# A change to a kernel

A Trainium2 kernel in raw Bass. Each change is traced through the code before it is run; then its result is given, and at the end why.

## The inputs

From the reference program:

~~~python
D_MODEL = 1024
BATCH = 1
SEQ = 512
DEPTH = 1
DEC_BATCH = 8
DEC_SEQ = 8
PAST_LEN = 4096
PAGE_SIZE = 128
ATT_HEADS = 4
ATT_HEAD_DIM = 64
ATT_V_DIM = 2 * ATT_HEAD_DIM
ATT_WIDTH = ATT_HEADS * ATT_V_DIM
SSD_HEADS = 8
SSD_HEAD_DIM = 64
SSD_WIDTH = SSD_HEADS * SSD_HEAD_DIM
SSD_GROUPS = 2
D_STATE = 128
CONV_W = 4
CONV_DIM = SSD_WIDTH + 2 * SSD_GROUPS * D_STATE
SSD_CHUNK = 128
MIX_WIDTH = ATT_WIDTH + SSD_WIDTH
IN_WIDTH = 3 * ATT_WIDTH + SSD_WIDTH + CONV_DIM + SSD_HEADS
SPLITS = [ATT_WIDTH, 2 * ATT_WIDTH, 3 * ATT_WIDTH, 3 * ATT_WIDTH + SSD_WIDTH,
          3 * ATT_WIDTH + SSD_WIDTH + CONV_DIM]
D_FF = 4 * D_MODEL
N_BUCKETS = 32
MAX_DISTANCE = 128
MAX_EXACT = N_BUCKETS // 2
Q_BLOCK = 128
EPS = 1e-6
kernel_name = "hymba_diffattn_ssd_decoder_step"
F32 = jnp.float32
~~~

The reference program's inputs, by name, type and shape:

~~~text
x_prompt: float32 [1, 512, 1024]
x_sample: float32 [8, 8, 1024]
cache_k: float32 [1, 320, 128, 4, 2, 64]
cache_v: float32 [1, 320, 128, 4, 128]
state_conv: float32 [1, 8, 3, 1024]
state_ssm: float32 [1, 8, 8, 64, 128]
page_table: int32 [8, 32]
c_prompt: float32 [1, 1024]
c_sample: float32 [8, 1024]
rel_bias: float32 [32, 4]
w_ada: float32 [1, 1024, 6144]
b_ada: float32 [1, 6144]
g_mix: float32 [1, 1024]
g_ffn: float32 [1, 1024]
w_in: float32 [1, 1024, 3080]
w_out: float32 [1, 1024, 1024]
lam_q1: float32 [1, 64]
lam_k1: float32 [1, 64]
lam_q2: float32 [1, 64]
lam_k2: float32 [1, 64]
subln_g: float32 [1, 128]
conv_w: float32 [1, 4, 1024]
conv_b: float32 [1, 1024]
dt_bias: float32 [1, 8]
a_log: float32 [1, 8]
d_skip: float32 [1, 8]
ssd_norm_g: float32 [1, 512]
w_up: float32 [1, 1024, 4096]
w_down: float32 [1, 4096, 1024]
g_final: float32 [1024]
~~~

## The kernel

This version passes the check below. Parts that the changes do not touch are left out, as marked.

~~~python
from contextlib import ExitStack
import concourse.bass as bass
from concourse import mybir
F32 = mybir.dt.float32
F32R = mybir.dt.float32r
I32 = mybir.dt.int32
ALU = mybir.AluOpType
ACT = mybir.ActivationFunctionType
AX = mybir.AxisListType.X
P = 128
D = 1024
KT = D // P
TP, NB, DT = 512, 8, 8
TS = NB * DT
T = TP + TS
HF = T // 2
MT = TP // P
PAGES, PAGE = 32, 128
H, HD, VD = 4, 64, 128
SH, SP_, NS, GR = 8, 64, 128, 2
# ... lines 21 to 28 left out
IP = 4
SLOTS = 4
SLOT = KT * IT
XPW = 3 + TP + NB * (DT + 3)
C_BADA, C_GMIX, C_GFFN, C_GFIN, C_CB, C_CW, C_SSD, C_SUB = 0, 48, 56, 64, 72, 80, 112, 116
NROW = 117
# ... lines 35 to 38 left out
class Tally:
    def __init__(self, sem):
        self.sem, self.n = sem, 0
    def up(self, ins):
        ins.then_inc(self.sem, 1)
        self.n = self.n + 1
def link(eng, ins, tally):
    tally.up(ins)
    eng.wait_ge(tally.sem, tally.n)
def program(nc, a, o, scratch):
    ctx = ExitStack()
    with ctx:
# ... lines 51 to 53 left out
        def S(name):
            if name not in sems:
                sems[name] = ctx.enter_context(nc.semaphore(name))
            return sems[name]
        SETUP_ACT = {"silu_exp": 1, "alog_exp": 2, "lam_exp": 3}
# ... lines 59 to 65 stand in the diff
            return sb(name, shape), rounded
        ring, ring_r = twin("ring", [P, SLOTS * SLOT])
        xT, xT_r = twin("xT", [P, KT, T])
        hT, hT_r = twin("hT", [P, KT, T])
        mix, mix_r = twin("mix", [P, KT, T])
        cst = sb("cst", [P, K_N])
        cols = sb("cols", [P, NROW])
        mod = sb("mod", [P, 48, 9])
        g1 = sb("g1", [P, KT, 9])
        g2 = sb("g2", [P, KT, 9])
        rs = sb("rs", [P, T])
        cT = sb("cT", [P, KT, 9])
        small = sb("small", [P, 64])
        rows = sb("rows", [P, 3, T])
        ptab = rows[32:33, :, :].rearrange("p r t -> p (r t)")[:, 0:NB * PAGES].bitcast(I32)
        tok = sb("tok", [P, 5, 3, SH])
        dec = sb("dec", [P, SH, MT + NB])
        arena, arena_r = twin("arena", [P, 27230])
        def at(off, *shape, parts=P, of=arena):
            n = 1
            for s in shape:
                n *= s
            v = of[0:parts, off:off + n]
            if len(shape) == 2:
                v = v.rearrange("p (a b) -> p a b", b=shape[1])
            if len(shape) == 3:
                v = v.rearrange("p (a b c) -> p a b c", b=shape[1], c=shape[2])
            if len(shape) == 4:
                v = v.rearrange("p (a b c d) -> p a b c d", b=shape[1], c=shape[2], d=shape[3])
            return v
        def at_r(off, *shape):
            return at(off, *shape, of=arena_r)
        kT = at(0, H, T)
        vtk = at(2304, 5, H * VD)
# ... lines 100 to 102 left out
        xp = at(8448, 8, XPW)
        qT = at(13272, H, TP)
        TMP = 15320
        xtok = at(TMP, 5, D)
# ... lines 107 to 126 left out
        xdt = at(TMP, 5, SH * SP_)
        xw = at(TMP + 2560, 5, SH * SP_)
# ... lines 129 to 136 stand in the diff
        xws = xw[0:TS, MT, :]
# ... lines 138 to 144 left out
        qcur = at(DEC + 13440, H, 32)
# ... lines 146 to 156 stand in the diff
        wdth, wdtl = at_r(TMP + 11440, KT, SH), at_r(TMP + 9856, KT, SH)
        mh, ml = hT_r, mix_r
        odt = at(14000, 2, H * TS)
        ytok = at(0, 2, D)
# ... lines 161 to 166 stand in the diff
        n_in = 12
        N_ADA1, N_ADA2 = 8, 16
        I_IN = N_ADA1
# ... lines 170 to 175 left out
        I_LAST = I_LOOP + 16 * (NB - 1)
        I_OUT = I_LAST + 8
        I_UP = I_OUT + 4
# ... lines 179 to 193 left out
        def split_high(act, n, i=0, step=0):
            arrived(act, n, i, step)
            if n >= I_OUT + 2 or I_IN + 2 <= n < I_OUT:
                act.wait_ge(S("ring_used"), i * step + (n - 1))
            nc.scalar.activation(high(n), slot(n), ACT.Copy).then_inc(S("w_high"), 1)
        def split_low(v, n, i=0, step=0):
            v.wait_ge(S("w_high"), i * step + (split(n) + 1))
            nc.vector.tensor_tensor(slot_r(n), slot(n), high(n), ALU.subtract).then_inc(S("w_low"), 1)
# ... lines 202 to 325 left out
        by_dve = [sum(1 for kind, _ in tiles[:n] if kind not in "v") for n in range(len(tiles) + 1)]
# ... lines 327 to 330 left out
                tile_sign.append(("ring_used", I_IN + first[kind] + (t // 5 if kind == "v" else t // 2) + 1))
# ... lines 332 to 335 left out
        def _(pool):
# ... lines 337 to 362 left out
            pool.wait_ge(S("ssm_ready"), 1)
# ... lines 364 to 369 stand in the diff
            with pool.Fori(0, NB - 1) as i:
                pool.wait_ge(S("s_ps"), i * 8 + 8)
                pool.wait_ge(S("q_ready"), i + 1)
# ... lines 373 to 402 stand in the diff
# ... lines 403 to 421 left out
# ... lines 422 to 429 stand in the diff
# ... lines 430 to 450 left out
            def dense(bp, bs, w, c0, m, fs, hi, lo, start=True, stop=True):
                for j, f in enumerate(fs):
                    for k, (a_, b_) in enumerate(((w[0], hi), (w[0], lo), (w[1], hi))):
                        s = start and j == 0 and k == 0
                        e = stop and j == len(fs) - 1 and k == 2
                        mm(bp[0:m, 0:HF], a_[:, j, c0:c0 + m], b_[:, f, 0:HF], start=s, stop=e)
                        ins = mm(bs[0:m, 0:HF], a_[:, j, c0:c0 + m], b_[:, f, HF:T], start=s, stop=e)
                return ins
# ... lines 459 to 470 left out
            def conv_ends():
                pe.wait_ge(S("ends_ready"), 8)
                for c in range(8):
                    ins = tr(bk[c // 4][0:27, (c % 4) * P:(c % 4 + 1) * P], gc[:, c, :], ident)
# ... lines 475 to 485 stand in the diff
                    k = I_IN + first["v"] + half
# ... lines 487 to 506 left out
            pe.wait_ge(S("ip_act"), len(tiles))
# ... lines 508 to 609 left out
            def ssd_y(h):
                t, r = h // 2, h % 2
                pe.wait_ge(S("g_ready"), h + 1)
                if r == 0 and t >= 2:
                    pe.wait_ge(S("y_sb"), t - 1)
# ... lines 615 to 629 stand in the diff
                ins = tr(bk[3][:, t * P:(t + 1) * P], prev[:, MT - 1, t * P:(t + 1) * P], ident)
# ... lines 631 to 641 left out
# ... lines 642 to 650 stand in the diff
                    mm(bk[2 * g][:, 0:HF], ones, hT[:, t, 0:HF], start=(t % 2 == 0), stop=(t % 2 == 1))
# ... lines 652 to 664 left out
            def turn_k(n, g, i=None, step=0):
                arrived(pe, n, i, step) if step else arrived(pe, n)
                src = slot(n).rearrange("p (q c) -> p q c", q=IP)
# ... lines 668 to 704 left out
            def turn_p(g, exps):
                if g % 2 == 0 and g < 8:
                    pe.wait_ge(S("exp_done"), exps + (g // 2 + 1))
                bank = bk[4 + 2 * (g % 2)]
# ... lines 709 to 714 left out
            def combine(i, new):
                pe.wait_ge(S("on_ready"), i + 1)
                pe.wait_ge(S("new_sb"), new)
                mm(bk[7][:, P:P + NB * H], on, sel, start=True, stop=True).then_inc(S("od_ps"), 1)
            for g in range(8):
                turn_k(I_DEC + g, g)
                if g >= 1:
# ... lines 722 to 728 stand in the diff
# ... lines 729 to 745 left out
# ... lines 746 to 755 stand in the diff
                    x = 2 * k + t
                    if x >= 2:
                        pe.wait_ge(S("op_sb"), x - 1)
                    bp, bs = bk[2 * (x % 2)], bk[2 * (x % 2) + 1]
# ... lines 760 to 766 stand in the diff
                    pe.wait_ge(S("down_sb"), KT + 2)
                with pe.Fori(0, 2) as i:
                    for k in range(4):
                        w = parts(pe, up + k, i, 4)
                        for t in range(2):
# ... lines 772 to 779 stand in the diff
                        c, kk = k // 2, k % 2
                        pe.wait_ge(S("u_ready"), UH * ph + 8 * (kk + 1))
                        for t in range(2):
                            if kk == 0:
                                pe.wait_ge(S("down_sb"), i * 4 + (KT * ph + 2 * c + t + 1))
                            bp, bs = ffn_banks(ph, c, t)
                            ins = dense(bp, bs, w, t * P, P, range(8 * kk, 8 * kk + 8), uh, ul, kk == 0, kk == 1)
                            if t == 1:
# ... lines 788 to 799 stand in the diff
                        ins = tr(bk[w % 4][0:n, k * P:(k + 1) * P], hT[:, 4 * half + k, m * P:m * P + n], ident)
                    ins.then_inc(S("yt_ps"), 1)
        @block.scalar
        def _(act):
            step = Tally(S("act_step"))
            def A(out, in_, f, **kw):
                return act.activation(out, in_, f, **kw)
# ... lines 807 to 859 stand in the diff
                    ins = A(qT[:, t, 0:HF], bp[:, 0:HF], ACT.Copy, scale=HD ** -0.5)
                elif kind == "k":
                    ins = A(kT[:, t, 0:HF], bp[:, 0:HF], ACT.Copy)
                elif kind == "v":
                    half, m = t // 5, t % 5
# ... lines 865 to 875 left out
                if 1 <= n <= 8:
# ... lines 877 to 882 left out
                    w0, b0 = cols[:, C_CW + c:C_CW + c + 1], cols[:, C_CB + c:C_CB + c + 1]
# ... lines 884 to 893 left out
                if n == 11:
                    act.wait_ge(S("dt_gap"), 1)
                    A(rows[0:SH, 2, :], rows[0:SH, 2, :], ACT.Exp).then_inc(S("dt_w"), 1)
                    A(small[0:SH, 24:36], small[0:SH, 24:36], ACT.Exp).then_inc(S("dt_w"), 1)
                if 12 <= n <= 15:
                    act.wait_ge(S("ip_act"), 9 + n - 11)
                    act.wait_ge(S("ip_dve"), 9 + n - 11)
# ... lines 901 to 906 stand in the diff
                    for j in range(2):
# ... lines 908 to 910 left out
                        A(pj[:, x % 2, j, 0:nk], bk[2 + 2 * (x % 2) + j][:, 0:nk], ACT.Exp,
                          bias=small[:, 36 + 2 * (x % 2) + j:37 + 2 * (x % 2) + j],
                          accum_out=small[:, 40 + 2 * (x % 2) + j:41 + 2 * (x % 2) + j]).then_inc(S("att_exp"), 1)
                if x >= 1:
                    y = x - 1
                    act.wait_ge(S("att_t"), y + 1)
                    if y >= 2:
# ... lines 918 to 926 stand in the diff
                A(hT[:, 4 + h, 0:TP], hT[:, 4 + h, 0:TP], ACT.Exp, scale=-0.5).then_inc(S("att_r"), 1)
# ... lines 928 to 940 left out
            for b in range(NB):
                act.wait_ge(S("h0t_ps"), b + 1)
# ... lines 943 to 954 stand in the diff
                A(hT[:, t, :], mix[:, 4 + t, :], ACT.Square).then_inc(S("ssd_sq"), 1)
# ... lines 956 to 982 left out
            for page in range(PAGES):
                copy_page(page)
                if page % IP == IP - 1:
# ... lines 986 to 991 stand in the diff
# ... lines 992 to 1000 left out
            link(act, A(odt[:, 1, :], bk[4][:, 0:H * TS], ACT.Ln, scale=1.0 / VD, bias=cst_eps), step)
# ... lines 1002 to 1014 stand in the diff
                    act.wait_ge(S("up_ps"), i * 4 + (8 * ph + x // 2 + 1))
                else:
                    act.wait_ge(S("ring_used"), i * 4 + (n + 1))
# ... lines 1018 to 1030 left out
            for ph in range(2):
                up, down = I_UP + 16 * ph, I_UP + 16 * ph + 8
# ... lines 1033 to 1037 left out
                if ph == 0:
                    with act.Fori(0, 2) as i:
                        for k in range(4):
                            split_high(act, down + k + 2, i, 4)
# ... lines 1042 to 1049 stand in the diff
                    .then_inc(S("h_prompt"), 1)
# ... lines 1051 to 1057 left out
        def _(v):
            step = Tally(S("dve_step"))
            def L(ins):
                link(v, ins, step)
            def bc(ap, shape):
                return ap.to_broadcast(shape)
# ... lines 1064 to 1066 left out
            v.memset(small[:, 62:63], 0.0).then_inc(S("eps_ready"), 1)
# ... lines 1068 to 1073 stand in the diff
            v.tensor_tensor(ctmp[0:9, :], ctmp[0:9, :], crow[0:9, :], ALU.mult).then_inc(S("setup_dve"), 1)
            v.wait_ge(S("setup_act"), SETUP_ACT["alog_exp"])
# ... lines 1076 to 1089 stand in the diff
            L(v.tensor_copy(small[:, 20:24], bk[6][:, 4:8]))
            L(v.tensor_tensor(small[:, 17:18], small[:, 19:20], small[:, 18:19], ALU.subtract))
            v.tensor_scalar(small[:, 17:18], small[:, 17:18], -0.2, None, ALU.add).then_inc(S("setup_dve"), 1)
# ... lines 1093 to 1105 left out
            v.wait_ge(S("xt_a"), 5)
            v.memset(small[:, 61:62], 0.0).then_inc(S("x_free"), 1)
            def norm(k):
# ... lines 1109 to 1126 stand in the diff
            def gain(g, t0, c0):
# ... lines 1128 to 1130 left out
            def copy_ada(n0, iters):
                with v.Fori(0, iters) as i:
                    for q in range(2):
                        v.wait_ge(S("ring_used"), i * SLOTS + (n0 + 2 * q + 2))
                        v.tensor_copy(adas[:, q, :], bk[4 + q][:, :]).then_inc(S("ada_sb"), 1)
            copy_ada(0, N_ADA1 // SLOTS)
            v.wait_ge(S("mod_ps"), N_ADA1 // SLOTS)
# ... lines 1138 to 1153 stand in the diff
                step.up(v.tensor_copy(gc[:, c, 0:3], xp[:, c, TP:3 + TP]))
# ... lines 1155 to 1175 left out
            for n, (kind, t) in enumerate(tiles):
# ... lines 1177 to 1205 left out
                if kind == "v":
# ... lines 1207 to 1213 stand in the diff
                if kind == "q":
# ... lines 1215 to 1230 left out
            v.wait_ge(S("ip_act"), len(tiles))
# ... lines 1232 to 1281 left out
                v.tensor_copy(mix[:, h, 0:TP], bk[0][:, :]).then_inc(S("att_o"), 1)
            for x in range(NU + 3):
# ... lines 1284 to 1289 left out
                if x >= 2 and x % 2 == 0 and x <= NU:
                    v.wait_ge(S("ring_used"), I_ADA2 + x)
                    v.tensor_copy(adas2[:, x // 2 - 1, :], bk[1][:, :]).then_inc(S("ada_sb"), 1)
# ... lines 1293 to 1300 stand in the diff
            take_mod(bk[1], 16, 32)
            gain(g2, 32, C_GFFN).then_inc(S("mod2"), 1)
            v.wait_ge(S("mod2"), 1)
            v.wait_ge(S("xa_ready"), 8)
            for m in range(5):
                n = P if m < MT else TS
                v.wait_ge(S("xtk_ps"), m + 1)
                src = bk[m % 2][0:n, :].rearrange("p (h q) -> p h q", h=SH)
# ... lines 1309 to 1327 left out
            v.tensor_copy(rs[:, 0:512], bk[3][:, :]).then_inc(S("final_ready"), 1)
# ... lines 1329 to 1349 stand in the diff
                    v.wait_ge(S("y_ps"), 2 * t + 2)
# ... lines 1351 to 1391 left out
            def take_scores(g, n):
                v.wait_ge(S("s_ps"), n + (g + 1))
                bank, dst = bk[2 + g % 2], sc[:, g * 512:(g + 1) * 512]
                if g < 7:
                    chain.up(v.tensor_reduce(small[:, 36 + g:37 + g], bank[:, :], AX, ALU.max))
                    v.tensor_copy(dst, bank[:, :]).then_inc(S("s_sb"), 1)
                else:
                    chain.up(v.tensor_tensor(dst[:, 384:512], bank[:, 384:512], nearb[:, DT:NBIAS], ALU.add))
                    v.tensor_copy(dst[:, 0:384], bank[:, 0:384]).then_inc(S("s_sb"), 1)
                    v.wait_ge(S("s_sb"), n + 8)
                    v.wait_ge(chain.sem, chain.n)
                    link(v, v.tensor_reduce(small[:, 43:44], dst, AX, ALU.max), chain)
# ... lines 1404 to 1431 left out
            for g in range(8):
# ... lines 1433 to 1441 stand in the diff
# ... lines 1442 to 1468 left out
            v.memset(small[:, 61:62], 0.0).then_inc(S("od_ready"), 1)
# ... lines 1470 to 1484 stand in the diff
                if x % 2 == 0:
                    v.wait_ge(S("op_ps"), x // 2 + 1)
                else:
                    v.wait_ge(S("ring_used"), I_OUT + x // 2 + 1)
                bp, bs = bk[2 * (x % 2)], bk[2 * (x % 2) + 1]
# ... lines 1490 to 1497 left out
                v.tensor_tensor(xs, xs, g8, ALU.add).then_inc(S("op_sb"), 1)
# ... lines 1499 to 1508 stand in the diff
            square = Tally(S("square"))
            down_step = Tally(S("down_step"))
            def up_low(ph, x, i):
                v.wait_ge(S("u_high"), i * 8 + (UH * ph + x + 1))
# ... lines 1513 to 1537 left out
                    v.tensor_tensor(xs, xs, g8, ALU.add).then_inc(S("down_sb"), 1)
            for ph in range(2):
# ... lines 1540 to 1552 left out
                else:
                    for i in range(2):
                        for k in range(4):
                            if 4 * i + k < 6:
                                split_low(v, down + 4 * i + k + 2)
# ... lines 1558 to 1564 stand in the diff
# ... lines 1565 to 1567 left out
                v.tensor_copy(ytok[0:n, m % 2, TP:D], bk[(2 * m + 1) % 4][0:n, :]).then_inc(S("yt_v"), 1)
# ... lines 1569 to 1627 left out
~~~

## The check

Each version is built for the chip and then run in the instruction-level simulator with its race detector on. The run must end, and the outputs must be finite and agree with the reference within bounds. A version can fail by a data race, a semaphore race, a deadlock, NaN or inf, wrong values, a read of memory that it has not written, or a refusal by the build. The simulator fills memory that was never written with NaN and refuses most reads of bytes that still belong to an earlier tile.

## Change 1, to the kernel above

~~~diff
--- before.py
+++ after.py
@@ -59,7 +59,6 @@
         SETUP_DVE = {"silu_rows": 1, "lam_prod": 2, "ct_ready": 3, "lam_ready": 4, "tables_ready": 5, "prefix_ready": 6}
         SETUP_PS = {"cols_ps": 1, "ct_ps": 2, "lam_ps": 3, "tables_ps": 4, "cs_ps": 5}
         SSD_PS = {"tok_ps": 1, "dec_ps": 2, "final_ps": 3}
-        X_READY = {"x1_ready": 1, "x2_ready": 2}
         def twin(name, shape):
             with ExitStack() as place:
                 rounded = place.enter_context(nc.sbuf_tensor(name + "_r", shape, F32R))
@@ -129,8 +128,8 @@
         prev = at(TMP + 5120, 4, SH * SP_)
         btk = at(TMP + 7168, 5, GR * NS)
         cbT = at(TMP + 8448, GR, T)
-        lg = at(TMP + 9600, 2, T)
-        ceb = at(TMP + 10752, 2, T)
+        lg = at(13272, 3, T)
+        ceb = at(TMP + 9600, 3, T)
         h0 = xT[:, :, :].rearrange("p a b -> p (a b)")[:, 0:4096].rearrange("p (b t q) -> p b t q", b=NB, t=4)
         h0T = hT[:, :, :].rearrange("p a b -> p (a b)")[:, 0:4096].rearrange("p (b t q) -> p b t q", b=NB, t=4)
         bblk = at(TMP + 9600, GR, NB, NS)
@@ -146,11 +145,12 @@
         on = at(DEC + 13568, P)
         nearb = mod[:, 0:16, :].rearrange("p a b -> p (a b)")[:, 0:NBIAS]
         sel = g1[:, :, :].rearrange("p a b -> p (a b)")[:, 0:NB * H]
-        xtok2 = at(8192, 5, D)
+        xtok2 = [at(4864, 2, TP), at(4864 + D, 2, TP), kT[:, 0:2, 0:TP], kT[:, 2:4, 0:TP], vtk[:, 0:2, :]]
         UH = NF // 2
         u = at(0, UH, T)
         ul, uh = at_r(0, UH, T), at_r(UH * T, UH, T)
         hh_ffn = at_r(2 * UH * T, KT, T)
+        sq = at(2 * UH * T, KT, T)
         wh_ffn = at_r(2 * UH * T + KT * T, 2, SLOT)
         hh_in, hl = xT_r, hT_r
         wh_in = [at_r(TMP + 2048, SLOT), at_r(TMP + 7640, SLOT)]
@@ -161,6 +161,8 @@
         ident = cst[:, K_ID:K_ID + P]
         ones = cst[:, K_ONE:K_ONE + P]
         bk = [ctx.enter_context(nc.psum_tensor(f"bank{i}", [P, 512], F32)) for i in range(8)]
+        def norm_banks(k):
+            return (bk[0], bk[1]) if k == 2 else (bk[6], bk[7])
         def ffn_banks(ph, c, t):
             b = 4 * ph if c is None else 4 * ((c + 1 + ph) % 2)
             return bk[b + 2 * t], bk[b + 2 * t + 1]
@@ -364,6 +366,12 @@
             for b in range(NB):
                 pool.dma_start(o["ssm_s"][b * 512:(b + 1) * 512, :].rearrange("(t p) n -> p t n", p=P), h0[:, b, :, :])\
                     .then_inc(S("ssm_stored"), 16)
+            pool.wait_ge(S("dec_start_a"), 1)
+            for m in range(MT):
+                pool.dma_start(xtok2[m], a["x_prompt"][0, m * P:(m + 1) * P, :].rearrange("p (a c) -> p a c", a=2))\
+                    .then_inc(S("x_reloaded"), 16)
+            pool.dma_start(xtok2[MT][0:TS, :, :], a["x_sample"].rearrange("b t (a c) -> (b t) a c", a=2))\
+                .then_inc(S("x_reloaded"), 16)
             pool.wait_ge(S("dec_start"), 1)
             pool.tensor_copy(qcur[:, :, 0:2 * DT], qbd[:, 0, :, :, :].rearrange("p h j t -> p h (j t)"))\
                 .then_inc(S("q_ready"), 1)
@@ -373,30 +381,24 @@
                 pool.tensor_copy(qcur[:, :, 0:2 * DT],
                                  qbd[:, bass.ds(i + 1, 1), :, :, :].rearrange("p a h j t -> p (a h) (j t)"))\
                     .then_inc(S("q_ready"), 1)
-            pool.wait_ge(S("od_ready"), 1)
-            pool.wait_ge(S("ssm_stored"), 16 * NB)
-            for m in range(MT):
-                pool.dma_start(xtok2[:, m, :], a["x_prompt"][0, m * P:(m + 1) * P, :]).then_inc(S("x_reloaded"), 16)
-            pool.dma_start(xtok2[0:TS, MT, :], a["x_sample"].rearrange("b t d -> (b t) d")).then_inc(S("x_reloaded"), 16)
         @block.tensor
         def _(pe):
             mm, tr = pe.matmul, pe.transpose
-            def turn_x(k, src):
-                pe.wait_ge(S("x_reloaded" if k else "x_loaded"), 16 * 5)
-                for m in range(5):
-                    n = P if m < MT else TS
-                    for half in range(2):
-                        w = 2 * m + half
-                        if w >= 4:
-                            pe.wait_ge(S("xt_a" if half == 0 else "xt_v"), 5 * k + (w - 4) // 2 + 1)
-                        for f in range(4):
-                            ins = tr(bk[w % 4][:, f * P:f * P + n],
-                                     src[0:n, m, (4 * half + f) * P:(4 * half + f + 1) * P], ident[0:n, 0:n])
-                        ins.then_inc(S("xt_ps"), 1)
+            def turn_x(k, m, src, banks):
+                n = P if m < MT else TS
+                for half in range(2):
+                    if m >= len(banks) // 2 or k:
+                        pe.wait_ge(S("xt_a" if half == 0 else "xt_v"), 5 * k + m - len(banks) // 2 + 1)
+                    for f in range(4):
+                        ins = tr(banks[(2 * m + half) % len(banks)][:, f * P:f * P + n],
+                                 src[0:n, half, f * P:(f + 1) * P], ident[0:n, 0:n])
+                    ins.then_inc(S("xt_ps"), 1)
             pe.wait_ge(S("params_loaded"), 16 * N_PAR)
             pe.wait_ge(S("ada_sb"), 2)
             tr(bk[4][:, 0:NROW], vrow[0:NROW, :], ident[0:NROW, 0:NROW]).then_inc(S("setup_ps"), 1)
-            turn_x(0, xtok)
+            pe.wait_ge(S("x_loaded"), 16 * 5)
+            for m in range(5):
+                turn_x(0, m, xtok[:, m, :].rearrange("p (a c) -> p a c", a=2), bk[0:4])
             pe.wait_ge(S("setup_dve"), SETUP_DVE["silu_rows"])
             for k in range(KT):
                 ins = tr(bk[5][:, k * 9:(k + 1) * 9], ctmp[0:9, k * P:(k + 1) * P], ident[0:9, 0:9])
@@ -422,8 +424,10 @@
             def norm_sum(k):
                 for f in range(KT):
                     pe.wait_ge(S("squares"), KT * k + f + 1)
-                    mm(bk[6][:, 0:HF], ones, hT[:, f, 0:HF], start=(f == 0), stop=(f == KT - 1))
-                    ins = mm(bk[7][:, 0:HF], ones, hT[:, f, HF:T], start=(f == 0), stop=(f == KT - 1))
+                    x = hT if k == 0 else sq
+                    b0, b1 = norm_banks(k)
+                    mm(b0[:, 0:HF], ones, x[:, f, 0:HF], start=(f == 0), stop=(f == KT - 1))
+                    ins = mm(b1[:, 0:HF], ones, x[:, f, HF:T], start=(f == 0), stop=(f == KT - 1))
                 ins.then_inc(S("ssum"), 1)
             def ada_parts(bank, j, w):
                 w = w.rearrange("p (k c) -> p k c", k=KT)
@@ -475,11 +479,10 @@
                 ins.then_inc(S("conv_ps"), 1)
                 pe.wait_ge(S("conv_rows"), 1)
             for n, (kind, t) in enumerate(tiles):
-                bp, bs = bk[2 * (n % 2)], bk[2 * (n % 2) + 1]
-                if n >= 2:
-                    pe.wait_ge(S("ip_act"), n - 1)
-                    if by_dve[n - 1] > 0:
-                        pe.wait_ge(S("ip_dve"), by_dve[n - 1])
+                bp, bs = bk[2 * (n % 4)], bk[2 * (n % 4) + 1]
+                if n >= 4:
+                    pe.wait_ge(S("ip_act"), n - 3)
+                    pe.wait_ge(S("ip_dve"), by_dve[n - 3])
                 sign = tile_sign[n][0]
                 if kind == "v":
                     half, m = t // 5, t % 5
@@ -615,15 +618,15 @@
                 y, ys = bk[4 + t % 2][64 * r:64 * r + 64, :], bk[6 + t % 2][64 * r:64 * r + 64, :]
                 hs = slice(h * SP_, (h + 1) * SP_)
                 for c in range(MT):
-                    mm(y[:, c * P:(c + 1) * P], xdt[:, c, hs], lg[:, h % 2, c * P:(c + 1) * P],
+                    mm(y[:, c * P:(c + 1) * P], xdt[:, c, hs], lg[:, h % 3, c * P:(c + 1) * P],
                        start=True, stop=(c == 0))
                     if c:
-                        mm(y[:, c * P:(c + 1) * P], prev[:, c - 1, hs], ceb[:, h % 2, c * P:(c + 1) * P],
+                        mm(y[:, c * P:(c + 1) * P], prev[:, c - 1, hs], ceb[:, h % 3, c * P:(c + 1) * P],
                            start=False, stop=True)
-                mm(ys[:, 0:TS], xdt[0:TS, MT, hs], lg[0:TS, h % 2, TP:T], start=True, stop=False)
+                mm(ys[:, 0:TS], xdt[0:TS, MT, hs], lg[0:TS, h % 3, TP:T], start=True, stop=False)
                 for b in range(NB):
                     ins = mm(ys[:, b * DT:(b + 1) * DT], h0T[:, b, t, 64 * r:64 * r + 64],
-                             ceb[:, h % 2, TP + b * DT:TP + (b + 1) * DT], start=False, stop=(b == NB - 1))
+                             ceb[:, h % 3, TP + b * DT:TP + (b + 1) * DT], start=False, stop=(b == NB - 1))
                 ins.then_inc(S("y_ps"), 1)
             pe.wait_ge(S("prev_done"), 1)
             for t in range(4):
@@ -642,9 +645,9 @@
             bcast(0)
             bcast(1)
             for h in range(SH):
-                ssd_y(h)
                 if h + 2 < SH:
                     bcast(h + 2)
+                ssd_y(h)
             for g in range(GR):
                 for t in (2 * g, 2 * g + 1):
                     pe.wait_ge(S("ssd_sq"), t + 1)
@@ -722,7 +725,13 @@
                     score(g - 1)
                 if g == 4:
                     new_scores()
+                if g >= 3:
+                    if g == 3:
+                        pe.wait_ge(S("x_reloaded"), 16 * 5)
+                    turn_x(1, g - 3, xtok2[g - 3], (bk[4], bk[6]))
             score(7)
+            pe.wait_ge(S("xt_a"), 10)
+            pe.wait_ge(S("xt_v"), 10)
             with pe.Fori(0, NB - 1) as i:
                 for what in STEPS:
                     kind, g = what[0], int(what[1:])
@@ -746,10 +755,7 @@
             combine(NB - 1, NB)
             pe.wait_ge(S("od_sq"), 1)
             mm(bk[4][:, 0:H * TS], ones, odt[:, 0, :], start=True, stop=True).then_inc(S("od_ss"), 1)
-            turn_x(1, xtok2)
             pe.wait_ge(S("mix_ready"), 2)
-            pe.wait_ge(S("xt_a"), 10)
-            pe.wait_ge(S("xt_v"), 10)
             for k in range(4):
                 w = parts(pe, I_OUT + k)
                 for t in range(2):
@@ -760,7 +766,6 @@
                     dense(bp, bs, w, t * P, P, range(KT), mh, ml)\
                         .then_inc(S("op_ps" if t == 0 else "ring_used"), 1)
             norm_sum(1)
-            pe.wait_ge(S("h_low"), 2 * KT)
             for ph in range(2):
                 up, down = I_UP + 16 * ph, I_UP + 16 * ph + 8
                 if ph == 1:
@@ -772,8 +777,14 @@
                             x = 2 * k + t
                             pe.wait_ge(S("up_sb"), i * 8 + (UH * ph + x + 1))
                             bp, bs = ffn_banks(ph, None, x % 2)
-                            dense(bp, bs, w, t * P, P, range(KT), hh_ffn, hl)\
-                                .then_inc(S("up_ps" if t == 0 else "ring_used"), 1)
+                            if ph == 0 and x == 0:
+                                for f in range(KT):
+                                    pe.wait_ge(S("h_low"), KT + f + 1)
+                                    ins = dense(bp, bs, [y[:, f:f + 1, :] for y in w], 0, P, (f,), hh_ffn, hl,
+                                                f == 0, f == KT - 1)
+                            else:
+                                ins = dense(bp, bs, w, t * P, P, range(KT), hh_ffn, hl)
+                            ins.then_inc(S("up_ps" if t == 0 else "ring_used"), 1)
                 with pe.Fori(0, 2) as i:
                     for k in range(4):
                         w = parts(pe, down + k, i, 4)
@@ -788,12 +799,14 @@
                                 ins.then_inc(S("ring_used"), 1)
                             elif kk == 1:
                                 ins.then_inc(S("down_ps"), 1)
+            pe.wait_ge(S("down_sb"), 4 + 2 * KT - 2)
             norm_sum(2)
-            pe.wait_ge(S("h_prompt"), 3 * KT)
             for m in range(5):
                 n = P if m < MT else TS
                 for half in range(2):
                     w = 2 * m + half
+                    if m == 0:
+                        pe.wait_ge(S("h_prompt"), 2 * KT + 4 * (half + 1))
                     if w >= 4:
                         pe.wait_ge(S("yt_a" if half == 0 else "yt_v"), (w - 4) // 2 + 1)
                     for k in range(4):
@@ -807,53 +820,54 @@
             act.wait_ge(S("params_loaded"), 16 * N_PAR)
             A(ctmp[0:9, :], crow[0:9, :], ACT.Exp, scale=-1.0).then_inc(S("setup_act"), 1)
             A(small[0:SH, 16:17], small[0:SH, 5:6], ACT.Exp).then_inc(S("setup_act"), 1)
-            def take_x(k):
-                for m in range(5):
-                    n = P if m < MT else TS
-                    w = 2 * m
-                    act.wait_ge(S("xt_ps"), 10 * k + w + 1)
-                    A(xT[:, 0:4, m * P:m * P + n], bk[w % 4][:, :].rearrange("p (k c) -> p k c", k=4)[:, :, 0:n],
-                      ACT.Copy).then_inc(S("xt_a"), 1)
-            take_x(0)
+            def take_x(k, m, bank):
+                n = P if m < MT else TS
+                act.wait_ge(S("xt_ps"), 10 * k + 2 * m + 1)
+                A(xT[:, 0:4, m * P:m * P + n], bank[:, :].rearrange("p (k c) -> p k c", k=4)[:, :, 0:n],
+                  ACT.Copy).then_inc(S("xt_a"), 1)
+            for m in range(5):
+                take_x(0, m, bk[2 * (m % 2)])
             act.wait_ge(S("setup_ps"), SETUP_PS["lam_ps"])
             A(small[:, 18:20], bk[6][:, 0:2], ACT.Exp).then_inc(S("setup_act"), 1)
             act.wait_ge(S("xt_v"), 5)
             act.wait_ge(S("xt_a"), 5)
-            def norm(k):
-                for f in range(KT):
-                    A(hT[:, f, :], xT[:, f, :], ACT.Square).then_inc(S("squares"), 1)
+            def squares(k, f):
+                A(hT[:, f, :] if k == 0 else sq[:, f, :], xT[:, f, :], ACT.Square).then_inc(S("squares"), 1)
+            def rstd(k):
                 act.wait_ge(S("ssum"), k + 1)
-                link(act, A(rs[:, 0:HF], bk[6][:, 0:HF], ACT.Ln, scale=1.0 / D, bias=cst_eps), step)
-                link(act, A(rs[:, HF:T], bk[7][:, 0:HF], ACT.Ln, scale=1.0 / D, bias=cst_eps), step)
+                b0, b1 = norm_banks(k)
+                link(act, A(rs[:, 0:HF], b0[:, 0:HF], ACT.Ln, scale=1.0 / D, bias=cst_eps), step)
+                link(act, A(rs[:, HF:T], b1[:, 0:HF], ACT.Ln, scale=1.0 / D, bias=cst_eps), step)
                 A(rs[:, :], rs[:, :], ACT.Exp, scale=-0.5).then_inc(S("rstd"), 1)
-            def modulate(k, g, sh):
-                for f in range(KT):
-                    act.wait_ge(S("xn"), KT * k + f + 1)
-                    A(hT[:, f, 0:TP], hT[:, f, 0:TP], ACT.Identity, scale=g[:, f, 0:1], bias=mod[:, sh + f, 0:1])\
-                        .then_inc(S("h_prompt"), 1)
+            def modulate(k, g, sh, hh):
+                for f in range(KT + 1):
+                    if f < KT:
+                        act.wait_ge(S("xn"), KT * k + f + 1)
+                        A(hT[:, f, 0:TP], hT[:, f, 0:TP], ACT.Identity, scale=g[:, f, 0:1], bias=mod[:, sh + f, 0:1])\
+                            .then_inc(S("h_prompt"), 1)
+                    if f >= 1:
+                        act.wait_ge(S("h_sample"), KT * k + f)
+                        act.wait_ge(S("h_prompt"), KT * k + f)
+                        A(hh[:, f - 1, :], hT[:, f - 1, :], ACT.Copy).then_inc(S("h_high"), 1)
             cst_eps = small[:, 63:64]
             act.wait_ge(S("eps_ready"), 1)
-            norm(0)
+            for f in range(KT):
+                squares(0, f)
+            rstd(0)
             act.wait_ge(S("x_free"), 1)
             act.wait_ge(S("tables_stored"), 16)
             act.wait_ge(S("wdt_loaded"), 16)
             A(wdth, wdt, ACT.Copy).then_inc(S("wdt_high"), 1)
             split_high(act, I_IN)
             split_high(act, I_IN + 1)
-            def high_parts(k, hh):
-                act.wait_ge(S("h_sample"), k + 1)
-                act.wait_ge(S("h_prompt"), KT * (k + 1))
-                for f in range(KT):
-                    A(hh[:, f, :], hT[:, f, :], ACT.Copy).then_inc(S("h_high"), 1)
             act.wait_ge(S("mod1"), 1)
-            modulate(0, g1, 0)
-            high_parts(0, hh_in)
+            modulate(0, g1, 0, hh_in)
             def sigmoid(out, x, done):
                 link(act, A(out, x, ACT.Exp, scale=-1.0), step)
                 link(act, A(out, out, ACT.Ln, bias=1.0), step)
                 A(out, out, ACT.Exp, scale=-1.0).then_inc(S(done), 1)
             for n, (kind, t) in enumerate(tiles):
-                bp = bk[2 * (n % 2)]
+                bp = bk[2 * (n % 4)]
                 sign, count = tile_sign[n]
                 act.wait_ge(S(sign), count)
                 if kind == "q":
@@ -901,6 +915,10 @@
                     sigmoid(mix[:, n - 8, :], zT[:, n - 12, :], "z_gate")
             NU = 16
             for x in range(NU + 1):
+                if x >= 7 and x % 4 == 3:
+                    h = x // 4 - 1
+                    act.wait_ge(S("att_o"), h + 1)
+                    A(hT[:, h, 0:TP], mix[:, h, 0:TP], ACT.Square).then_inc(S("att_sq"), 1)
                 if x < NU:
                     h, qb = x // MT, x % MT
                     nk = (qb + 1) * P
@@ -918,9 +936,8 @@
                         act.wait_ge(S("att_v"), y - 1)
                     nk = (y % MT + 1) * P
                     A(pts[:, y % 2, 0:nk], bk[6 + y % 2][:, 0:nk], ACT.Copy).then_inc(S("att_pt"), 1)
-            for h in range(H):
-                act.wait_ge(S("att_o"), h + 1)
-                A(hT[:, h, 0:TP], mix[:, h, 0:TP], ACT.Square).then_inc(S("att_sq"), 1)
+            act.wait_ge(S("att_o"), H)
+            A(hT[:, H - 1, 0:TP], mix[:, H - 1, 0:TP], ACT.Square).then_inc(S("att_sq"), 1)
             for h in range(H):
                 act.wait_ge(S("att_ss"), h + 1)
                 link(act, A(hT[:, 4 + h, 0:TP], bk[2 + h][:, :], ACT.Ln, scale=1.0 / VD, bias=cst_eps), step)
@@ -943,12 +960,12 @@
                 A(h0T[:, b, :, :].rearrange("p t q -> p (t q)"), bk[b % 2][:, :], ACT.Copy).then_inc(S("h0t_sb"), 1)
             for h in range(SH):
                 act.wait_ge(S("seg"), 5 * (h + 1))
-                if h >= 2:
-                    act.wait_ge(S("y_ps"), h - 1)
-                step.up(A(ceb[:, h % 2, 0:TP], bk[h % 2][:, :], ACT.Exp))
-                A(ceb[:, h % 2, TP:T], bk[2 + h % 2][:, 0:TS], ACT.Exp).then_inc(S("cexp"), 1)
-                step.up(A(lg[:, h % 2, 0:TP], lg[:, h % 2, 0:TP], ACT.Exp))
-                A(lg[0:TS, h % 2, TP:T], lg[0:TS, h % 2, TP:T], ACT.Exp).then_inc(S("lexp"), 1)
+                if h >= 3:
+                    act.wait_ge(S("y_ps"), h - 2)
+                step.up(A(ceb[:, h % 3, 0:TP], bk[h % 2][:, :], ACT.Exp))
+                A(ceb[:, h % 3, TP:T], bk[2 + h % 2][:, 0:TS], ACT.Exp).then_inc(S("cexp"), 1)
+                step.up(A(lg[:, h % 3, 0:TP], lg[:, h % 3, 0:TP], ACT.Exp))
+                A(lg[0:TS, h % 3, TP:T], lg[0:TS, h % 3, TP:T], ACT.Exp).then_inc(S("lexp"), 1)
             for t in range(4):
                 act.wait_ge(S("y_gated"), t + 1)
                 act.wait_ge(S("y_ps"), SH)
@@ -986,6 +1003,10 @@
                     f = page // IP
                     A(mh[:, f, 0:TP if f < H else T], mix[:, f, 0:TP if f < H else T], ACT.Copy)\
                         .then_inc(S("m_high"), 1)
+                    if f >= 3:
+                        if f == 3:
+                            act.wait_ge(S("ssm_stored"), 16 * NB)
+                        take_x(1, f - 3, bk[4])
             with act.Fori(0, NB - 1) as i:
                 for page in range(PAGES):
                     copy_page(page, i)
@@ -1002,13 +1023,13 @@
             A(odt[:, 1, :], odt[:, 1, :], ACT.Exp, scale=-0.5).then_inc(S("od_r"), 1)
             act.wait_ge(S("mix_ready"), 1)
             A(mh[:, 0:H, TP:T], mix[:, 0:H, TP:T], ACT.Copy).then_inc(S("m_high"), 1)
-            take_x(1)
-            for k in range(4):
-                split_high(act, I_OUT + 2 + k)
-            act.wait_ge(S("x_ready"), X_READY["x1_ready"])
-            norm(1)
-            modulate(1, g2, 24)
-            high_parts(1, hh_ffn)
+            for f in range(KT):
+                act.wait_ge(S("op_sb"), f + 1)
+                squares(1, f)
+                if f % 2 == 1:
+                    split_high(act, I_OUT + 2 + f // 2)
+            rstd(1)
+            modulate(1, g2, 24, hh_ffn)
             def up_tile(ph, x, i):
                 n = I_UP + 16 * ph + x // 2
                 if x % 2 == 0:
@@ -1042,8 +1063,10 @@
                 else:
                     for k in range(6):
                         split_high(act, down + k + 2)
-            act.wait_ge(S("x_ready"), X_READY["x2_ready"])
-            norm(2)
+            for f in range(KT):
+                act.wait_ge(S("down_sb"), KT + 4 + f + 1)
+                squares(2, f)
+            rstd(2)
             for f in range(KT):
                 act.wait_ge(S("xn"), KT * 2 + f + 1)
                 A(hT[:, f, :], hT[:, f, :], ACT.Copy, scale=cols[:, C_GFIN + f:C_GFIN + f + 1])\
@@ -1068,6 +1091,7 @@
             v.wait_ge(S("params_loaded"), 16 * N_PAR)
             v.wait_ge(S("setup_ps"), SETUP_PS["cols_ps"])
             L(v.tensor_copy(cols[:, :], bk[4][:, 0:NROW]))
+            L(v.tensor_scalar(cols[:, C_SUB:C_SUB + 1], cols[:, C_SUB:C_SUB + 1], 0.8, None, ALU.mult))
             v.wait_ge(S("setup_act"), SETUP_ACT["silu_exp"])
             L(v.tensor_scalar(ctmp[0:9, :], ctmp[0:9, :], 1.0, None, ALU.add))
             L(v.reciprocal(ctmp[0:9, :], ctmp[0:9, :]))
@@ -1076,14 +1100,13 @@
             L(v.tensor_scalar(small[0:SH, 16:17], small[0:SH, 16:17], -1.0, None, ALU.mult))
             v.tensor_tensor(small[0:HD, 12:14], small[0:HD, 0:2], small[0:HD, 2:4], ALU.mult)\
                 .then_inc(S("setup_dve"), 1)
-            def take_x(k):
-                for m in range(5):
-                    n = P if m < MT else TS
-                    w = 2 * m + 1
-                    v.wait_ge(S("xt_ps"), 10 * k + w + 1)
-                    v.tensor_copy(xT[:, 4:8, m * P:m * P + n],
-                                  bk[w % 4][:, :].rearrange("p (k c) -> p k c", k=4)[:, :, 0:n]).then_inc(S("xt_v"), 1)
-            take_x(0)
+            def take_x(k, m, bank):
+                n = P if m < MT else TS
+                v.wait_ge(S("xt_ps"), 10 * k + 2 * m + 2)
+                v.tensor_copy(xT[:, 4:8, m * P:m * P + n], bank[:, :].rearrange("p (k c) -> p k c", k=4)[:, :, 0:n])\
+                    .then_inc(S("xt_v"), 1)
+            for m in range(5):
+                take_x(0, m, bk[2 * (m % 2) + 1])
             v.wait_ge(S("setup_ps"), SETUP_PS["ct_ps"])
             v.tensor_copy(cT[:, :, :], bk[5][:, 0:72].rearrange("p (k c) -> p k c", k=KT)).then_inc(S("setup_dve"), 1)
             v.wait_ge(S("setup_act"), SETUP_ACT["lam_exp"])
@@ -1109,18 +1132,27 @@
                 v.wait_ge(S("rstd"), k + 1)
                 for f in range(KT):
                     v.tensor_tensor(hT[:, f, :], xT[:, f, :], rs[:, :], ALU.mult).then_inc(S("xn"), 1)
-            def modulate(k, g, sh):
-                v.wait_ge(S("xn"), KT * (k + 1))
-                for f in range(KT):
-                    hs = hT[:, f, TP:T].rearrange("p (b t) -> p b t", b=NB)
-                    step.up(v.tensor_tensor(hs, hs, bc(g[:, f, 1:9].unsqueeze(2), [P, NB, DT]), ALU.mult))
-                v.wait_ge(step.sem, step.n)
-                for f in range(KT):
-                    hs = hT[:, f, TP:T].rearrange("p (b t) -> p b t", b=NB)
-                    ins = v.tensor_tensor(hs, hs, bc(mod[:, sh + f, 1:9].unsqueeze(2), [P, NB, DT]), ALU.add)
-                    if f < KT - 1:
-                        step.up(ins)
-                ins.then_inc(S("h_sample"), 1)
+            mod_step = Tally(S("mod_step"))
+            def modulate(k, g, sh, hh):
+                v.wait_ge(S("rstd"), k + 1)
+                for j in range(KT + 4):
+                    if j < KT:
+                        v.tensor_tensor(hT[:, j, :], xT[:, j, :], rs[:, :], ALU.mult).then_inc(S("xn"), 1)
+                    if 1 <= j <= KT:
+                        f = j - 1
+                        hs = hT[:, f, TP:T].rearrange("p (b t) -> p b t", b=NB)
+                        v.wait_ge(S("xn"), KT * k + f + 1)
+                        mod_step.up(v.tensor_tensor(hs, hs, bc(g[:, f, 1:9].unsqueeze(2), [P, NB, DT]), ALU.mult))
+                    if 2 <= j <= KT + 1:
+                        f = j - 2
+                        hs = hT[:, f, TP:T].rearrange("p (b t) -> p b t", b=NB)
+                        v.wait_ge(mod_step.sem, KT * k + f + 1)
+                        v.tensor_tensor(hs, hs, bc(mod[:, sh + f, 1:9].unsqueeze(2), [P, NB, DT]), ALU.add)\
+                            .then_inc(S("h_sample"), 1)
+                    if j >= 4:
+                        f = j - 4
+                        v.wait_ge(S("h_high"), KT * k + f + 1)
+                        v.tensor_tensor(hl[:, f, :], hT[:, f, :], hh[:, f, :], ALU.subtract).then_inc(S("h_low"), 1)
             def take_mod(bank, t0, nt):
                 L(v.tensor_tensor(mod[:, t0:t0 + nt, :], bank[:, 0:nt * 9].rearrange("p (t c) -> p t c", c=9),
                                   bc(cols[:, C_BADA + t0:C_BADA + t0 + nt].unsqueeze(2), [P, nt, 9]), ALU.add))
@@ -1138,16 +1170,10 @@
             take_mod(bk[3], 0, 16)
             gain(g1, 8, C_GMIX).then_inc(S("mod1"), 1)
             v.wait_ge(S("mod1"), 1)
-            norm(0)
-            modulate(0, g1, 0)
+            split_low(v, I_IN)
+            modulate(0, g1, 0, hh_in)
             v.wait_ge(S("wdt_high"), 1)
             v.tensor_tensor(wdtl, wdt, wdth, ALU.subtract).then_inc(S("wdt_low"), 1)
-            split_low(v, I_IN)
-            def low_parts(k, hh):
-                for f in range(KT):
-                    v.wait_ge(S("h_high"), KT * k + f + 1)
-                    v.tensor_tensor(hl[:, f, :], hT[:, f, :], hh[:, f, :], ALU.subtract).then_inc(S("h_low"), 1)
-            low_parts(0, hh_in)
             split_low(v, I_IN + 1)
             L(v.scalar_tensor_tensor(sel, picks[:, 1, :], small[:, 17:18], picks[:, 0, :], ALU.mult, ALU.add))
             def conv_taps(c):
@@ -1207,7 +1233,7 @@
                     if tile_sign[n][0] == "ring_used" and tile_sign[n][1] + 1 < I_IN + n_in:
                         split_low(v, tile_sign[n][1] + 1)
                     continue
-                bs = bk[2 * (n % 2) + 1]
+                bs = bk[2 * (n % 4) + 1]
                 sign, count = tile_sign[n]
                 v.wait_ge(S(sign), count)
                 sv = bs[:, TP - HF:HF].rearrange("p (b t) -> p b t", b=NB)
@@ -1293,8 +1319,8 @@
             v.wait_ge(S("att_o"), 4)
             for h in range(H):
                 v.wait_ge(S("att_r"), h + 1)
-                L(v.tensor_tensor(mix[:, h, 0:TP], mix[:, h, 0:TP], hT[:, 4 + h, 0:TP], ALU.mult))
-                v.tensor_scalar(mix[:, h, 0:TP], mix[:, h, 0:TP], cols[:, C_SUB:C_SUB + 1], 0.8, ALU.mult, ALU.mult)\
+                v.scalar_tensor_tensor(mix[:, h, 0:TP], mix[:, h, 0:TP], cols[:, C_SUB:C_SUB + 1], hT[:, 4 + h, 0:TP],
+                                       ALU.mult, ALU.mult)\
                     .then_inc(S("att_n"), 1)
             v.wait_ge(S("att_n"), H)
             v.wait_ge(S("mod_ps"), N_ADA1 // SLOTS + 1)
@@ -1329,21 +1355,21 @@
             for h in range(SH + 2):
                 if h < SH:
                     v.wait_ge(S("cs_bc"), h + 1)
-                    if h >= 2:
-                        v.wait_ge(S("y_ps"), h - 1)
+                    if h >= 3:
+                        v.wait_ge(S("y_ps"), h - 2)
                     for c in range(MT):
-                        v.scalar_tensor_tensor(lg[:, h % 2, c * P:(c + 1) * P], bk[h % 2][:, c * P:(c + 1) * P],
+                        v.scalar_tensor_tensor(lg[:, h % 3, c * P:(c + 1) * P], bk[h % 2][:, c * P:(c + 1) * P],
                                                tok[:, c, 1, h:h + 1], cst[:, K_NM:K_NM + P], ALU.subtract, ALU.add)\
                             .then_inc(S("seg"), 1)
-                    v.scalar_tensor_tensor(lg[0:TS, h % 2, TP:T], bk[2 + h % 2][0:TS, 0:TS], tok[0:TS, MT, 1, h:h + 1],
+                    v.scalar_tensor_tensor(lg[0:TS, h % 3, TP:T], bk[2 + h % 2][0:TS, 0:TS], tok[0:TS, MT, 1, h:h + 1],
                                            cst[0:TS, K_NMS:K_NMS + TS], ALU.subtract, ALU.add).then_inc(S("seg"), 1)
                 if 1 <= h <= SH:
                     k, g = h - 1, (h - 1) // 4
                     v.wait_ge(S("cb_sb"), 3)
                     v.wait_ge(S("lexp"), k + 1)
-                    step.up(v.tensor_tensor(lg[:, k % 2, 0:TP], lg[:, k % 2, 0:TP], cbT[:, g, 0:TP], ALU.mult))
-                    step.up(v.tensor_tensor(lg[0:TS, k % 2, TP:T], lg[0:TS, k % 2, TP:T], cbT[0:TS, g, TP:T], ALU.mult))
-                    v.tensor_tensor(ceb[:, k % 2, :], ceb[:, k % 2, :], xp[:, 6 + g, 0:T], ALU.mult)\
+                    step.up(v.tensor_tensor(lg[:, k % 3, 0:TP], lg[:, k % 3, 0:TP], cbT[:, g, 0:TP], ALU.mult))
+                    step.up(v.tensor_tensor(lg[0:TS, k % 3, TP:T], lg[0:TS, k % 3, TP:T], cbT[0:TS, g, TP:T], ALU.mult))
+                    v.tensor_tensor(ceb[:, k % 3, :], ceb[:, k % 3, :], xp[:, 6 + g, 0:T], ALU.mult)\
                         .then_inc(S("g_ready"), 1)
                 if h >= 2 and h % 2 == 1:
                     t = (h - 2) // 2
@@ -1433,9 +1459,15 @@
                 v.wait_ge(S("m_high"), g + 1)
                 end = TP if g < H else T
                 step.up(v.tensor_tensor(ml[:, g, 0:end], mix[:, g, 0:end], mh[:, g, 0:end], ALU.subtract))
-                take_scores(g, 0)
-                if g == 3:
+                if g >= 1:
+                    take_scores(g - 1, 0)
+                if g == 4:
                     take_new(0, 0)
+                if g >= 3:
+                    if g == 3:
+                        v.wait_ge(S("ssm_stored"), 16 * NB)
+                    take_x(1, g - 3, bk[6])
+            take_scores(7, 0)
             largest(0)
             v.memset(small[:, 61:62], 0.0).then_inc(S("od_sb"), 1)
             v.wait_ge(S("od_sb"), 1)
@@ -1470,15 +1502,14 @@
             v.wait_ge(S("ssm_stored"), 16 * NB)
             v.wait_ge(S("od_r"), 1)
             r4 = odt[:, 1, :].rearrange("p (h t) -> p h t", h=H)
-            L(v.tensor_tensor(mix[:, 0:H, TP:T], mix[:, 0:H, TP:T], r4, ALU.mult))
-            v.tensor_scalar(mix[:, 0:H, TP:T], mix[:, 0:H, TP:T], cols[:, C_SUB:C_SUB + 1], 0.8, ALU.mult, ALU.mult)\
+            v.scalar_tensor_tensor(mix[:, 0:H, TP:T], mix[:, 0:H, TP:T], cols[:, C_SUB:C_SUB + 1], r4,
+                                   ALU.mult, ALU.mult)\
                 .then_inc(S("mix_ready"), 1)
             split_low(v, I_OUT)
             split_low(v, I_OUT + 1)
             v.wait_ge(S("m_high"), KT + 1)
             v.tensor_tensor(ml[:, 0:H, TP:T], mix[:, 0:H, TP:T], mh[:, 0:H, TP:T], ALU.subtract)\
                 .then_inc(S("mix_ready"), 1)
-            take_x(1)
             v.wait_ge(S("xt_a"), 10)
             v.wait_ge(S("xt_v"), 10)
             for x in range(KT):
@@ -1499,10 +1530,7 @@
                 v.wait_ge(S("op_sb"), x + 1)
                 if x % 2 == 1:
                     split_low(v, I_OUT + 2 + x // 2)
-            v.memset(small[:, 61:62], 0.0).then_inc(S("x_ready"), 1)
-            norm(1)
-            modulate(1, g2, 24)
-            low_parts(1, hh_ffn)
+            modulate(1, g2, 24, hh_ffn)
             for k in range(4):
                 v.memset(small[:, 61:62], 0.0).then_inc(S("down_sb"), 1)
                 v.wait_ge(S("down_sb"), k + 1)
@@ -1558,7 +1586,6 @@
                             if k % 2 == 1:
                                 down_tiles(ph, k // 2, i)
             v.wait_ge(S("down_sb"), 2 * KT + 4)
-            v.memset(small[:, 61:62], 0.0).then_inc(S("x_ready"), 1)
             norm(2)
             for m in range(5):
                 n = P if m < MT else TS
~~~

### Trace

1. Hunks, in order.
   - `X_READY` goes.
   - `lg` moves to `at(13272, 3, T)`, `ceb` to `at(TMP + 9600, 3, T)`.
   - `xtok2` becomes five views in 4864..6912, `kT` and `vtk`.
   - `sq` is new at 18432; `norm_banks` puts norm 2 on banks 0 and 1.
   - Pool reloads x after `dec_start_a`.
   - `turn_x`/`take_x` go per block, and their second use joins the decode `g` loop on banks 4 and 6.
   - In-projection tiles use four bank pairs.
   - SSD is triple-buffered and `bcast(h + 2)` precedes `ssd_y(h)`.
   - The first up tile waits per `h_low`.
   - Squares follow `op_sb` and `down_sb`.
   - `modulate` is pipelined and `h_sample` now counts 8 a round.
   - `C_SUB` is pre-scaled by 0.8; score taking lags by one.

2. Spaces. T = 576. `lg` is 13272..15000, inside dead `qT` (13272..15320); `xp` ends at 8448 + 8*603 = 13272. `ceb` is 24920..26648, below 27230. `cbT` ends at 24920. `sq` is 18432..23040; `uh` ends at 18432 and `wh_ffn` begins at 23040. `kT` is 0..2304 and `vtk` 2304..4864, so the first two reload blocks start just after. The third to fifth take only prompt columns of `kT` and `vtk[:, 0:2]`; sample keys and `vtk[:, 4]` survive. No overlap shows.

3. First `turn_x(0, m)`: m = 2 waits for `xt_a` 0 + 2 - 2 + 1 = 1, as the old formula gave. Its readers take `bk[2 * (m % 2)]` and the bank after it, matching `(2m + half) % 4`.

4. `modulate`, k = 0. Does it lock? DVE j = 0 and 1 raise `xn`; j = 2 adds sample 0 and raises `h_sample` 1; j = 4 waits for `h_high` 1. ScalarE at f = 1 needs `xn` 2, `h_sample` 1, `h_prompt` 1, all available by j = 2. Last: j = 11 wants `h_high` 8; ScalarE f = 8 needs `h_sample` 8, given at j = 9. `hh_in` overwrites `xT[f-1]` only after `h_sample` f, which follows the DVE read of that row. The in-place add waits for `mod_step` KT*k+f+1. For k = 1 the counts begin at 8 and match.

5. `split_low(v, I_IN)` moves ahead of `modulate`. ScalarE issues `split_high(act, I_IN)` before its wait on `mod1`, so the DVE wait for `w_high` is met.

6. In-projection, bank pair n % 4. Tile 4 waits for `ip_act` 1 and `by_dve[1]`; tile n waits for n - 3 tiles, exactly tile n-4. Both readers use `2 * (n % 4)`. Banks 6 and 7 last held norm 0, read before `rstd`, which precedes the h values used here. The call site of `conv_ends`, which uses banks 0 and 1, is left out.

7. Attention squares. x = 7, 11, 15 give h = 0, 1, 2. Could waiting for `att_o` inside ScalarE's loop lock? At x = 7 ScalarE has supplied exponentials through x = 6 and transposed copies through y = 5; head 0 needs only blocks 0..3. DVE runs to NU + 3, so head 0 is due about three steps after block 3. The pipeline body is only partly printed, but that lag fits.

8. SSD. Slot h % 3 is reused after `y_ps` h - 2, meaning head h - 3 has finished. h = 3 waits for 1. `bcast(h + 2)` overwrites bank h % 2 before `ssd_y(h)`: is that bank drained? The old order drained it through `g_ready`. The body of `bcast` is left out; `cexp` is incremented after the last bank read of each head and no printed line waits for it, so its waiter is hidden. That is consistent with a wait in `bcast`, though not shown. Progress: v at h = 3 wants `y_ps` 2, which needs `g_ready` 2 (given at h = 2) and `bcast(3)`, which precedes `ssd_y(1)`. At h = 5 `y_ps` 4 needs `g_ready` 4, given at h = 4. No cycle.

9. Reload. Pool waits for `dec_start_a` before writing 4864..6912 and `kT`, `vtk`. Its increment is not printed, nor is the buffer at 4864; nothing is concluded. Five DMAs share `x_reloaded` and PE waits for the full 80; the Trainium skill on DMA says only a full count shows that data has landed, and this is the full total.

10. Decode loop. PE at g = 3 runs `turn_k(3)`, `score(2)`, then `turn_x(1, 0)` on banks 4 and 6, waiting for `xt_a` 5 (already there). ScalarE at f = 3 takes bank 4 at `xt_ps` 11, DVE bank 6 at 12. m = 1 waits for 6; m = 4 at g = 7 waits for 9. Both readers wait for `ssm_stored` 128 before overwriting `h0` in `xT`. DVE takes scores g - 1 at iteration g, as PE issues `score(g - 1)`; `take_new` at g = 4 follows `new_scores`. `take_scores(7, 0)` follows the loop, as does `score(7)`. PE then waits for 10 and 10 before `turn_p` can touch banks 4 and 6. The bank of `new_scores` is left out.

11. Output projection. ScalarE waits for `op_sb` f + 1, squares into `sq` rather than `hT`, which is `mh` and still read by PE. After f = 1 it splits I_OUT + 2, needing `ring_used` I_OUT + 1, already true once `op_sb` is 2. DVE splits low after x = 1, so PE k = 2 gets its weights. `norm_sum(1)` on banks 6 and 7 does not meet projection banks 0..3. `hh_ffn` overwrites `sq` only after `ssum`.

12. First up tile: f waits for `h_low` 8 + f + 1, start on f = 0, stop on f = 7, slice `f:f + 1` with j = 0 inside `dense`. In the second `Fori` trip those constants already hold. Banks 0..3 were read before `op_sb` 8, which `squares` 16 implies.

13. Norm 2. `down_sb` totals 4 + 8 + 8 = 20. ScalarE row f waits for 13 + f, after phase 1's up matmuls have finished with `hh_ffn`. PE waits for 18: the tiles left are i = 1, c = 1, on banks 4..7, so banks 0 and 1 are free. Output transposes wait for `h_prompt` 20 and 24, after both `Ln` reads of banks 0 and 1.

14. `C_SUB` is scaled once, linked, and both later uses drop 0.8. The fused operands are SBUF, equal shapes, with a [P, 1] scalar.

15. No printed line yields a fault. The riskiest accesses are the early reload, closed as far as seen by `pool.wait_ge(S("dec_start_a"), 1)`, and the earlier `bcast`, resting on a hidden wait. The new norm 2 banks are closed by `pe.wait_ge(S("down_sb"), 4 + 2 * KT - 2)`. The forecast is a pass; a data race in an unprinted ordering would be the next likeliest result.

Verdict before the run: it passes the check (chance of passing: 68 in 100).

### Result

The version passed the check.

## Why change 1 passed

A near version failed with a data race:

~~~text
PsumBankConflict: PSUM bank conflict (core 0): DVE READ(bank6) and the earlier PE WRITE(bank6) both use PSUM bank 6, partitions 0-31, and nothing orders them: the earlier instruction is PE instruction #8137 and engine DVE is only synchronized with PE instructions through #8136.
Prior Instruction I-7826 :  PE Matmult wait:S[squares]>=17 out=[dt.float32@bank6_set:[[512, 128], [1, 288]]] in=[dt.float32@arena_set+18432:[[27230, 128], [1, 288]], dt.float32@cst_set+128:[[465, 128], [1, 128]]] start_tensor_calc=True stop_tensor_calc=False tile_size=(128, 128) tile_position=(0, 0) 
[cut]
~~~

From that version to this one:

~~~diff
--- before.py
+++ after.py
@@ -162,4 +162,6 @@
         ones = cst[:, K_ONE:K_ONE + P]
         bk = [ctx.enter_context(nc.psum_tensor(f"bank{i}", [P, 512], F32)) for i in range(8)]
+        def norm_banks(k):
+            return (bk[0], bk[1]) if k == 2 else (bk[6], bk[7])
         def ffn_banks(ph, c, t):
             b = 4 * ph if c is None else 4 * ((c + 1 + ph) % 2)
@@ -424,6 +426,7 @@
                     pe.wait_ge(S("squares"), KT * k + f + 1)
                     x = hT if k == 0 else sq
-                    mm(bk[6][:, 0:HF], ones, x[:, f, 0:HF], start=(f == 0), stop=(f == KT - 1))
-                    ins = mm(bk[7][:, 0:HF], ones, x[:, f, HF:T], start=(f == 0), stop=(f == KT - 1))
+                    b0, b1 = norm_banks(k)
+                    mm(b0[:, 0:HF], ones, x[:, f, 0:HF], start=(f == 0), stop=(f == KT - 1))
+                    ins = mm(b1[:, 0:HF], ones, x[:, f, HF:T], start=(f == 0), stop=(f == KT - 1))
                 ins.then_inc(S("ssum"), 1)
             def ada_parts(bank, j, w):
@@ -797,4 +800,5 @@
                             elif kk == 1:
                                 ins.then_inc(S("down_ps"), 1)
+            pe.wait_ge(S("down_sb"), 4 + 2 * KT - 2)
             norm_sum(2)
             for m in range(5):
@@ -832,6 +836,7 @@
             def rstd(k):
                 act.wait_ge(S("ssum"), k + 1)
-                link(act, A(rs[:, 0:HF], bk[6][:, 0:HF], ACT.Ln, scale=1.0 / D, bias=cst_eps), step)
-                link(act, A(rs[:, HF:T], bk[7][:, 0:HF], ACT.Ln, scale=1.0 / D, bias=cst_eps), step)
+                b0, b1 = norm_banks(k)
+                link(act, A(rs[:, 0:HF], b0[:, 0:HF], ACT.Ln, scale=1.0 / D, bias=cst_eps), step)
+                link(act, A(rs[:, HF:T], b1[:, 0:HF], ACT.Ln, scale=1.0 / D, bias=cst_eps), step)
                 A(rs[:, :], rs[:, :], ACT.Exp, scale=-0.5).then_inc(S("rstd"), 1)
             def modulate(k, g, sh, hh):
~~~

It could most easily have broken where `norm(2)` now starts early. In the original kernel `act.wait_ge(S("x_ready"), X_READY["x2_ready"])` held every square until DVE had met `down_sb` 20. Now `squares(2, f)` starts at `down_sb` 13 + f, so the PE sum may begin while DVE still drains down tiles.

The last four tiles (i = 1) use `ffn_banks(1, c, t)`: c = 0 takes banks 0..3, c = 1 takes banks 4..7. The near version summed into banks 6 and 7. Its message names a PE matmul waiting `squares>=17`, reading arena offset 18432 (`sq`) and writing bank 6, against a DVE read of bank 6; that read is likely the down tile c = 1, t = 1.

This version uses `(bk[0], bk[1]) if k == 2`, and `pe.wait_ge(S("down_sb"), 4 + 2 * KT - 2)` asks for 18. Counts 17 and 18 are the c = 0 tiles, so banks 0..3 are drained; counts 19 and 20 concern banks 4..7 only. `rstd` reads the same banks.

The deciding rule, from the message and from the Trainium skill on PSUM, is that two engines' accesses to one bank and quadrant must be ordered. The simulator pass settles nothing about the chip (not run there).

The trace in hindsight. The forecast was right, and step 13 decided it: 4 + 16 = 20 in all, wait 18, remaining tiles on banks 4..7. Step 2 is false in "No overlap shows": `bblk` also starts at 24920 and runs 2048 elements to 26968, across `ceb`, and `odt` at 14000..14512 lies inside `lg`; only time separates them. The other counts stand on recounting, including `y_ps` 2 at h = 3, which comes from `2 * t + 2`. Steps 6, 7, 8, 9 and 10 rested partly on left-out lines: `conv_ends`, the attention body, `bcast`, the `dec_start_a` increment and the bank of `new_scores`. The pass settles those doubts for the simulator only.

To carry over. When one wait for a whole result becomes per-row waits, list which PSUM banks the remaining tiles still occupy, and check that the consumer's banks are not among them or that its waits cover the last accesses to them.
